# A change to a kernel

A Trainium2 kernel in raw Bass. Each change is traced through the code before it is run; then its result is given, and at the end why.

## The inputs

From the reference program:

~~~python
D_MODEL = 1024
BATCH = 1
SEQ = 256
DEPTH = 1
CHUNK = 64
RET_HEADS = 4
RET_DK = 128
RET_DV = 256
RET_QK_WIDTH = RET_HEADS * RET_DK
RET_V_WIDTH = RET_HEADS * RET_DV
LRU_WIDTH = 1024
LRU_BLOCKS = 4
LRU_BLOCK = LRU_WIDTH // LRU_BLOCKS
LRU_CONV = 4
LRU_C = 8.0
LRU_MIN_RAD = 0.9
LRU_MAX_RAD = 0.999
D_FF = 3 * D_MODEL
FFN_CONV = 3
ROPE_BASE = 10000.0
RMS_EPS = 1e-6
GN_EPS = 1e-6
IN_SIZES = (RET_QK_WIDTH, RET_QK_WIDTH, RET_V_WIDTH, RET_V_WIDTH,
            LRU_WIDTH, LRU_WIDTH, D_MODEL, D_MODEL)
D_IN = sum(IN_SIZES)
SPLIT_POINTS = tuple(sum(IN_SIZES[:i + 1]) for i in range(len(IN_SIZES) - 1))
DEPTH_2 = 2
D_MIX = D_MODEL
GLA_HEADS = 4
GLA_DV = 64
GLA_DK = GLA_DV // 2
GLA_GATE_RANK = 16
GLA_TAU = 16.0
GLA_CHUNK = 64
CONV_CH = D_MIX // 4
CONV_WIDTH = 31
SWA_Q_HEADS = 8
SWA_KV_HEADS = 2
SWA_HEAD_DIM = 64
SWA_WINDOW = 128
SWA_BLOCK = 128
D_FF_2 = 2816
LN_EPS = 1e-5
_drawn_inputs = setup_inputs
def setup_inputs(seed=0):
    out = dict(first_inputs(seed))
    for name, value in second_inputs(seed + 1).items():
        if name != "x":
            out[name + "_2"] = value
    return out
def setup_inputs(seed=0):
    import zlib
    import numpy as np
    out = dict(_drawn_inputs(seed))
    spreads = {}
    factors = {'merge_gate_b': 8.0,
     'ret_gn_w': 4.042,
     'lru_b_r': 52.164,
     'lru_b_i': 29.375,
     'ffn_conv_b': 2.881,
     'conv_ln_b_2': 3.617,
     'lru_conv_b': 3.187,
     'norm2_w': 2.786}
    for name, (base, spread) in spreads.items():
        noise = np.random.default_rng([zlib.crc32(name.encode()), seed]).standard_normal(out[name].shape)
        drawn = base * np.exp(spread * noise) if base else spread * noise
        out[name] = __import__('jax').numpy.asarray(drawn.astype(out[name].dtype))
    for name, factor in factors.items():
        out[name] = (out[name] * factor).astype(out[name].dtype)
    return out
~~~

## The kernel

This version passes the check below. Parts that the changes do not touch are left out, as marked.

~~~python
from contextlib import ExitStack
import numpy as np
import concourse.bass as bass
from concourse import mybir
F32 = mybir.dt.float32
F32R = mybir.dt.float32r
I32 = mybir.dt.int32
U8 = mybir.dt.uint8
ACT = mybir.ActivationFunctionType
ALU = mybir.AluOpType
AX = mybir.AxisListType.X
P = 128
T = 256
TT = T // P
D = 1024
KT = D // P
UC = 256
FT = UC // P
NS = 3
# ... lines 20 to 24 left out
SWH, SWD = 8, 64
GH, GDK, GDV = 4, 32, 64
TAPS = 31
LEV = 8
# ... lines 29 to 43 left out
UL_MIX = NF2 + 12
# ... lines 45 to 51 left out
G1_LRUO = 40
G1_OUT = 44
G1_UP = 48
G1_DOWN = G1_UP + NF1
G1_END = G1_DOWN + 4
GL_DOWN_A = NF2
GL_MIX = NF2 + 4
GL_WOUT = GL_MIX + 9
GL_UP_B = GL_WOUT + 4
GL_DOWN_B = GL_UP_B + NF2
GL = GL_DOWN_B + 4
# ... lines 63 to 69 stand in the diff
(ST_G0, ST_G1, ST_G2, ST_CMEAN, ST_GLA, ST_CVAR, ST_G3, ST_G4, ST_G5, ST_L) = range(10)
BANK_MIX, BANK_WOUT, BANK_UP_B = NF2 % 3, (NF2 + 9) % 3, (NF2 + 13) % 3
VCOL = 128
V1 = {"norm1": 0, "gate_b": 8, "gn": 24, "lconv_w": 32, "lconv_b": 64, "b_r": 72, "b_i": 80, "lam": 88,
      "norm2": 96, "norm_f": 104}
V1B = {"fconv_w": 0, "fconv_b": 72}
VL = {"norm": 0, "conv_w": 48, "conv_b": 110, "ln_g": 112, "ln_b": 114, "gla_g": 116}
def tables():
    t = {}
    a = np.arange(P)
    t["ident"] = np.eye(P)
# ... lines 81 to 89 left out
        after = (a[:, None] > mid[None, :]) & (a[:, None] <= a[None, :])
        before = (a[:, None] > a[None, :]) & (a[:, None] <= mid[None, :])
# ... lines 92 to 105 left out
    names, at, parts = {}, 0, []
# ... lines 107 to 113 left out
def after(eng, s, n, e=0):
# ... lines 115 to 118 left out
def build(nc, io, out):
    with ExitStack() as ctx:
        def sb(name, shape, dt=F32, scope=ctx):
            return scope.enter_context(nc.sbuf_tensor(name, shape, dt))
        def sem(name):
            return ctx.enter_context(nc.semaphore(name))
# ... lines 125 to 127 left out
        a_hi, a_lo = sb("a_hi", [P, KT, T], F32R), sb("a_lo", [P, KT, T], F32R)
# ... lines 129 to 135 left out
        ident, means, headsel = const("ident"), const("means"), const("headsel")
        masks = sb("masks", [P, LEV, P], U8)
        vecs = sb("vecs", [P, 4, VCOL])
        var2, rstd2 = sb("var2", [P, 2]), sb("rstd2", [P, 2])
# ... lines 140 to 160 left out
        v_ret = e4[:, :, :].rearrange("p (t a) n -> p t (a n)", t=TT)
        st_ret = sq[:, :, :].rearrange("p a b -> p (a b)")
        masks_f32 = e7[:, 0:4, :].rearrange("p k n -> p (k n)")
        pos_i, ang_t, ang = e4[:, 0, :].bitcast(I32), e5, e6
        ff = ExitStack()
        h_hi, h_lo = sb("h_hi", [P, NF1, T], F32R, scope=ff), sb("h_lo", [P, NF1, T], F32R, scope=ff)
        th, hb, ab = (sb(n, [P, NS, T], scope=ff) for n in ("th", "hb", "ab"))
        gu = sb("gu", [P, NS, 2, T], scope=ff)
        ff.close()
        m2 = ExitStack()
        ek = sb("ek", [P, 2, TT, LEV, P], scope=m2)
        qg, kg = sb("qg", [P, T], scope=m2), sb("kg", [P, T], scope=m2)
        vg = sb("vg", [P, TT, 256], scope=m2)
        s_gla = sb("s_gla", [P, TT, GH, P], scope=m2)
        s_cross = sb("s_cross", [P, GH, P], scope=m2)
        lg = sb("lg", [P, 5, TT * P], scope=m2)
        qs, ks = sb("qs", [P, 4, T], scope=m2), sb("ks", [P, T], scope=m2)
        vs = sb("vs", [P, TT, P], scope=m2)
        ss = sb("ss", [P, SWH, 384], scope=m2)
        mx = sb("mx", [P, 4, 16], scope=m2)
        ca = sb("ca", [P, 2, T], scope=m2)
        up = sb("up", [P, 2, T + TAPS - 1], scope=m2)
        yc = [sb(f"yc{n}", [P, 2, T], scope=m2) for n in range(2)]
        gr, og, th2, sq2 = (sb(n, [P, 2, T], scope=m2) for n in ("gr", "og", "th2", "sq2"))
        m2.close()
        cg, cub = gu[:, :, 0, :], gu[:, :, 1, :]
        qe = sq[:, :, :].rearrange("p (t a) (b i) -> p t (a b) i", t=TT, b=2)
        pt = ek[:, :, :, :, :].rearrange("p a t n i -> p (a t n) i")
        stream = [ctx.enter_context(nc.psum_tensor(f"stream{n}", [P, 512], F32)) for n in range(3)]
        psm = ctx.enter_context(nc.psum_tensor("psm", [P, 4, 512], F32))
        ps7 = ctx.enter_context(nc.psum_tensor("ps7", [P, 512], F32))
        raw_loaded = [sem(f"raw_loaded{s}") for s in range(NS)]
        w_hi_ready, w_split, unit_used = sem("w_hi_ready"), sem("w_split"), sem("unit_used")
        rg_done, group_evac = sem("rg_done"), sem("group_evac")
        psm_full, psm_free, ps7_full, ps7_free, stat_full = (sem(n) for n in (
            "psm_full", "psm_free", "ps7_full", "ps7_free", "stat_full"))
        x_loaded, small_loaded, out_ready, out_stored = (sem(n) for n in (
            "x_loaded", "small_loaded", "out_ready", "out_stored"))
        pool_init, dve_chain, act_chain = sem("pool_init"), sem("dve_chain"), sem("act_chain")
        sq_sum, hb_ready = sem("sq_sum"), sem("hb_ready")
        x_ready, sq_ready, var_ready, rstd_ready, normed, a_hi_ready, a_split = (sem(n) for n in (
            "x_ready", "sq_ready", "var_ready", "rstd_ready", "normed", "a_hi_ready", "a_split"))
        mean_ready, var8_ready, rstd8_ready = sem("mean_ready"), sem("var8_ready"), sem("rstd8_ready")
        op_ready, op_hi_ready, op_split = sem("op_ready"), sem("op_hi_ready"), sem("op_split")
        th_ready, h_hi_ready, h_split, tap_ready, conv_done, csq_ready, cube_ready = (sem(n) for n in (
            "th_ready", "h_hi_ready", "h_split", "tap_ready", "conv_done", "csq_ready", "cube_ready"))
        ang_ready, trig_ready, swapped, rot_done, act_gate, lam_arg, lam_exp, lru_conv0, lru_act = (sem(n) for n in (
# ... lines 208 to 215 stand in the diff
            "og_sq", "yc_ready", "yc_sq", "silu_in", "silu_th", "ss_ready", "ss_exp", "p_ready"))
        N_SMALL = 7
        def rows(ap, r0=0, n=KT):
            return ap[r0:r0 + n * P, :].rearrange("(k p) n -> p k n", p=P)
        def pair2(bank):
            return bank.rearrange("p (a b) -> p a b", a=2)
        block = ctx.enter_context(nc.Block())
        @block.sync
        def _(sp):
            def fill(c, e, halves):
                s = c % NS
                if not (isinstance(e, int) and c + NS * e < NS):
                    after(sp, w_split, c - NS + 1, e * NS)
                for dst, src in halves(raw[s]):
                    sp.dma_start(dst, src).then_inc(raw_loaded[s], 16)
# ... lines 231 to 240 left out
            cols = [at + UC * i for at, m in ((0, 2), (512, 2), (1024, 4), (3072, 4), (4096, 4), (2048, 4))
# ... lines 242 to 261 left out
            with sp.Fori(0, 2) as i:
                for j in range(6):
                    src = rows(io["ffn_w_down"][0], KT * P * (j % 3))
                    fill(U1_DOWN + j, i * 2, plain(src[:, :, bass.ds(i * 512 + UC * (j // 3), UC)]))
            def ffn(c, l, f):
                g_rows, u_rows = rows(io["ffn_w_gate_2"][l, f]), rows(io["ffn_w_up_2"][l, f])
                fill(c, 0, pair(g_rows[:, :, 0:P], u_rows[:, :, 0:P]))
                with sp.Fori(0, (NF2 - 1) // 3) as i:
                    for j in range(3):
                        at = bass.ds(i * (3 * P) + (j + 1) * P, P)
                        fill(c + 1 + j, i, pair(g_rows[:, :, at], u_rows[:, :, at]))
                with sp.Fori(0, 2) as i:
                    for j in range(6):
                        n = min(KT, NF2 - KT * (j % 3))
                        src = rows(io["ffn_w_down_2"][l, f], KT * P * (j % 3), n)
                        fill(c + NF2 + j, i * 2, plain(src[:, :, bass.ds(i * 512 + UC * (j // 3), UC)], n))
            for l in range(LAYERS):
# ... lines 279 to 285 left out
                for n in range(2):
                    col = 1296 + P * n
# ... lines 288 to 294 left out
            sp.dma_start(out[0].rearrange("(t p) d -> p t d", p=P),
                         hn[:, :, :].rearrange("p (t a) n -> p t (a n)", t=TT)).then_inc(out_stored, 16)
# ... lines 297 to 346 left out
        def _(act):
# ... lines 348 to 352 left out
            def hi(c, e=0):
                if isinstance(e, int) and c + NS * e >= TOTAL_UNITS:
                    return
                s = c % NS
                queries = sum(q <= c and q % NS == s for q in QUERY_UNITS)
                after(act, raw_loaded[s], 32 * (c // NS + 1 + queries), e * 32)
                if not (isinstance(e, int) and c + NS * e < NS):
                    after(act, unit_used, c - NS + 1, e * NS)
                nc.scalar.activation(w_hi[s][:, :, :], raw[s][:, :, :], ACT.Copy).then_inc(w_hi_ready, 1)
# ... lines 362 to 437 left out
            for n in range(8):
# ... lines 439 to 445 left out
                dst = la if n < 4 else i_gate
                for f in range(2):
                    k = 2 * (n % 4) + f
                    col = 8 * (n // 4) + k
# ... lines 450 to 458 left out
            for n in range(8):
                hi(U1_GATES + n + 2)
                g = G1_GATES + n
                act.wait_ge(unit_used, U1_GATES + n + 1)
                dst = ga if n < 4 else gb
                for f in range(2):
                    k = 2 * (n % 4) + f
                    col = 16 + 8 * (n // 4) + k
                    nc.scalar.activation(dst[:, k, :], stream[g % 3][:, f * T:f * T + T], ACT.Tanh,
                                         bias=half_b[:, col:col + 1], scale=0.5).then_inc(act_gate, 1)
# ... lines 469 to 482 left out
            def hidden_hi(j, e3, ready, before):
                after(act, ready, before + j + 1, e3)
                dst = h_hi[:, j, :] if isinstance(e3, int) else h_hi[:, bass.ds(e3 + j, 1), :].rearrange("p o n -> p (o n)")
                nc.scalar.activation(dst, hb[:, j % 3, :], ACT.Copy).then_inc(h_hi_ready, 1)
            def ff1_step(j, e, e3):
                def col(name, extra):
                    at = V1B[name] + extra + j
                    return vecs[:, 1, at:at + 1] if isinstance(e3, int) else vecs[:, 1, bass.ds(e3 + at, 1)]
                after(act, unit_used, U1_UP + j + 1, e3)
                nc.scalar.activation(cg[:, j % 3, :], stream[j % 3][:, 0:T], ACT.Identity, bias=col("fconv_b", 0),
                                     scale=col("fconv_w", 2 * NF1)).then_inc(tap_ready, 1)
# ... lines 494 to 498 left out
                nc.scalar.activation(cub[:, j % 3, :], cg[:, j % 3, :], ACT.Square).then_inc(csq_ready, 1)
# ... lines 500 to 535 left out
            for l in range(LAYERS):
                c0, g0 = U1_END + UL * l, G1_END + GL * l
                psm0, ps70, st0, op0 = PSM_1 + PSM_L * l, PS7_1 + PS7_L * l, ST_1 + ST_L * l, 7 + 2 * l
# ... lines 539 to 542 left out
                cm, gm = c0 + UL_MIX, g0 + GL_MIX
                def bank(n):
                    return stream[(BANK_MIX + n) % 3]
                def read_out(n, *parts):
                    act.wait_ge(unit_used, cm + n + 1)
                    for dst, src, scale in parts:
                        ins = nc.scalar.activation(dst, src, ACT.Copy, scale=scale)
                    ins.then_inc(group_evac, 1)
# ... lines 551 to 555 left out
                act.wait_ge(ps7_full, ps70 + PS7_Z + 1)
                link(nc.scalar.activation(lg[:, 0, :], ps7[:, 0:T], ACT.Abs))
                nc.scalar.activation(lg[:, 0, :], lg[:, 0, :], ACT.Exp, scale=-1.0).then_inc(ez_ready, 1)
                hi(cm + 4)
                read_out(2, (ca[:, :, :], pair2(bank(2)[:, :]), 0.5))
                hi(cm + 5)
                act.wait_ge(unit_used, cm + 4)
                nc.scalar.activation(th2[:, :, :], pair2(bank(3)[:, :]), ACT.Tanh, scale=0.5).then_inc(group_evac, 1)
                hi(cm + 6)
                act.wait_ge(lev_ready, l + 1)
                for t in range(TT):
                    for m in range(2):
                        ins = nc.scalar.activation(ek[:, 0, t, 4 * m:4 * m + 4, :],
                                                   psm[:, 2 * t + m, :].rearrange("p (n i) -> p n i", n=4), ACT.Exp)
                    ins.then_inc(e_ready, 1)
                read_out(4, (ks[:, :], bank(4)[:, 0:T], 1.0),
                         (vs[:, :, :], bank(4)[:, T:2 * T].rearrange("p (t n) -> p t n", t=TT), 1.0))
                hi(cm + 7)
# ... lines 574 to 581 stand in the diff
                act.wait_ge(ss_ready, l + 1)
                nc.scalar.activation(mx[:, 2, :], mx[:, 2, :], ACT.Exp)
# ... lines 584 to 589 stand in the diff
                act.wait_ge(sums_ready, l + 1)
# ... lines 591 to 610 stand in the diff
                operand_hi(b_hi[:, 2:4, :], hn[:, 2:4, :], op(op0 + 2))
                operand_hi(b_hi[:, 4:8, :].rearrange("p (b f) n -> p b (f n)", b=2), psm[:, 0:2, :], (pv_full, l + 1))
                for n in range(4):
                    hi(cm + 11 + n)
                    bank_squares(cm + 9 + n, stream[(BANK_WOUT + n) % 3], n)
                x_hi(3 * l + 2, 2 + l, 32)
                ffn(c0 + UL_UP_B, g0 + GL_UP_B, (2 * l + 1) * NF2)
        @block.vector
        def _(dve):
            V = nc.vector
            chain = {"n": 0, "e": 0}
            count = {"a_lo": 0, "op_lo": 0}
            def mark(ins):
                chain["n"] += 1
                ins.then_inc(dve_chain, 1)
# ... lines 626 to 635 left out
            def operand_lo(dst, src, hi_part):
                count["op_lo"] += 1
                dve.wait_ge(op_hi_ready, count["op_lo"])
                V.tensor_tensor(dst, src, hi_part.bitcast(F32), ALU.subtract).then_inc(op_split, 1)
            def variance(st):
                dve.wait_ge(stat_full, st + 1)
                V.tensor_scalar(var2[:, :], ps7[:, 0:2], RMS_EPS, None, ALU.add).then_inc(var_ready, 1)
            def inv_rms(st, p7):
                variance(st)
                dve.wait_ge(ps7_full, p7 + 1)
                V.tensor_copy(rb[:, :], ps7[:, T:2 * T]).then_inc(ps7_free, 1)
                dve.wait_ge(ps7_free, p7 + 1)
            def pre_norm(st, p7, group, col):
                inv_rms(st, p7)
                def lo_tile(k):
                    count["a_lo"] += 1
                    dve.wait_ge(a_hi_ready, count["a_lo"])
# ... lines 653 to 661 left out
            def x_lo(k, group, col):
                count["a_lo"] += 1
                dve.wait_ge(a_hi_ready, count["a_lo"])
                V.scalar_tensor_tensor(out=a_lo[:, k, :], in0=x[:, k, :], scalar=vecs[:, group, col + k:col + k + 1],
                                       in1=a_hi[:, k, :].bitcast(F32), op0=ALU.mult, op1=ALU.subtract).then_inc(a_split, 1)
# ... lines 667 to 673 left out
            def post_norm(st, p7, next_gain=None):
                variance(st)
                dve.wait_ge(ps7_full, p7 + 1)
                at = []
                for k in range(KT + 2):
                    if k < KT:
# ... lines 680 to 682 left out
                        else:
                            ins.then_inc(ps7_free, 1)
                    if 1 <= k <= KT:
                        if k < KT:
                            dve.wait_ge(dve_chain, at[k - 1])
                        else:
                            dve.wait_ge(ps7_free, p7 + 1)
# ... lines 690 to 719 left out
            dve.wait_ge(psm_full, PSM_X + 1)
            for n in range(4):
                ins = V.tensor_copy(x[:, 2 * n:2 * n + 2, :], pair2(psm[:, n, :]))
            ins.then_inc(psm_free, 1)
# ... lines 724 to 773 left out
            at = [0] * KT
            for n in range(4):
# ... lines 776 to 787 left out
                if n < 3:
                    tap = 2 - n
                    for k in range(KT):
# ... lines 791 to 794 left out
                        col = V1["lconv_w"] + 8 * tap + k
# ... lines 796 to 803 left out
            def heads(tile, b):
# ... lines 805 to 850 left out
            for n in range(8):
                lo(U1_GATES + n + 2)
                dve.wait_ge(act_gate, 20 + 2 * n + 2)
                dst = (ga if n < 4 else gb)[:, 2 * (n % 4):2 * (n % 4) + 2, :]
# ... lines 855 to 874 left out
            for n in range(4):
# ... lines 876 to 880 left out
                dst = ga[:, 2 * n:2 * n + 2, :]
                V.tensor_tensor(dst, dst, pair2(stream[g % 3][:, :]), ALU.mult).then_inc(group_evac, 1)
            for n in range(4):
# ... lines 884 to 886 left out
                dst, acc = gb[:, 2 * n:2 * n + 2, :], ga[:, 2 * n:2 * n + 2, :]
# ... lines 888 to 893 left out
            for n in range(4):
# ... lines 895 to 897 left out
                dst = x[:, 2 * n:2 * n + 2, :]
# ... lines 899 to 912 left out
            def ff1_step(j, e, e3):
                def col(tap):
                    at = V1B["fconv_w"] + NF1 * tap + j
# ... lines 916 to 918 left out
                bank, c = stream[j % 3], cg[:, j % 3, :]
# ... lines 920 to 946 left out
            for n in range(4):
# ... lines 948 to 950 left out
                dst = x[:, 2 * n:2 * n + 2, :]
# ... lines 952 to 990 left out
            for l in range(LAYERS):
                c0, g0 = U1_END + UL * l, G1_END + GL * l
                psm0, ps70, st0, h0 = PSM_1 + PSM_L * l, PS7_1 + PS7_L * l, ST_1 + ST_L * l, NF1 + 2 * NF2 * l
# ... lines 994 to 1000 left out
                cm, gm = c0 + UL_MIX, g0 + GL_MIX
                def bank(n):
                    return stream[(BANK_MIX + n) % 3]
                conv_at = []
                def conv(steps):
                    for _ in range(steps):
                        n = len(conv_at)
                        tap, f = n // 2, n % 2
                        acc, src, w = yc[tap % 2][:, f, :], up[:, f, tap:tap + T], vec("conv_w", n)
# ... lines 1010 to 1013 left out
                        else:
                            dve.wait_ge(dve_chain, conv_at[n - 4])
                            ins = V.scalar_tensor_tensor(out=acc, in0=src, scalar=w, in1=acc, op0=ALU.mult, op1=ALU.add)
                        conv_at.append(mark(ins))
                def gla_scores(n):
                    t, heads = n // 4, slice(2 * (n % 2), 2 * (n % 2) + 2)
                    dve.wait_ge(zeroed, 2 * l + 1)
                    if n >= 2:
                        dve.wait_ge(psm_free, psm0 + PSM_GLA + n - 1)
                    dve.wait_ge(psm_full, psm0 + PSM_GLA + n + 1)
                    for m in range(4):
                        level = 4 * (n // 2 % 2) + m
                        ins = V.copy_predicated(s_gla[:, t, heads, :], masks[:, level:level + 1, :].broadcast_to([P, 2, P]),
                                                psm[:, heads, m * P:m * P + P])
                        if m < 3:
                            written = mark(ins)
                            conv(1)
                            dve.wait_ge(dve_chain, written)
                    ins.then_inc(psm_free, 1)
                    conv(1)
                def window_scores(b):
                    dve.wait_ge(psm_full, psm0 + PSM_SWA + b + 1)
# ... lines 1036 to 1039 left out
                    ins.then_inc(psm_free, 1)
                lo(cm + 2)
                lo(cm + 3)
                dve.wait_ge(ez_ready, l + 1)
                V.tensor_scalar(lg[:, 1, :], ps7[:, 0:T], 0.0, None, ALU.min).then_inc(ps7_free, 1)
                half_log1p(lg[:, 4, :], lg[:, 2, :], lg[:, 3, :], lg[:, 0, :])
                dve.wait_ge(ps7_free, ps70 + PS7_Z + 1)
                V.scalar_tensor_tensor(out=lg[:, 1, :], in0=lg[:, 4, :], scalar=-2.0, in1=lg[:, 1, :],
                                       op0=ALU.mult, op1=ALU.add).then_inc(glog_ready, 1)
                lo(cm + 4)
                dve.wait_ge(zeroed, 2 * l + 2)
                dve.wait_ge(group_evac, gm + 4)
# ... lines 1052 to 1058 left out
                for t in range(TT):
                    dve.wait_ge(e_ready, TT * l + t + 1)
# ... lines 1061 to 1063 left out
                ins.then_inc(qe_ready, 1)
                window_scores(0)
                conv(4)
                lo(cm + 8)
                conv(6)
                window_scores(1)
                dve.wait_ge(psm_free, psm0 + PSM_SWA + 2)
                V.tensor_reduce(mx[:, 0, 0:8], ss[:, :, 0:T], AX, ALU.max)
                link(V.tensor_reduce(mx[:, 0, 8:16], ss[:, :, T:384], AX, ALU.max))
                link(V.tensor_tensor(mx[:, 1, :], mx[:, 0, :], sinks[:, l, :], ALU.max))
                V.tensor_tensor(mx[:, 2, :], sinks[:, l, :], mx[:, 1, :], ALU.subtract)
# ... lines 1075 to 1081 stand in the diff
                    if n == 5:
                        dve.wait_ge(group_evac, gm + 9)
# ... lines 1084 to 1093 stand in the diff
                dve.wait_ge(ps7_full, ps70 + PS7_PV + 1)
                V.tensor_copy(og[:, :, :], pair2(ps7[:, :])).then_inc(ps7_free, 1)
                def over_tiles2(ap):
                    return ap.rearrange("p (o n) -> p o n", o=1).broadcast_to([P, 2, T])
                dve.wait_ge(conv_full, 2 * l + 1)
                dve.wait_ge(yc_ready, l + 1)
                V.tensor_tensor(yc[0][:, :, :], yc[0][:, :, :], over_tiles2(cbank[:, T:2 * T]), ALU.subtract).then_inc(centred, 1)
                dve.wait_ge(stat_full, st0 + ST_GLA + 1)
                V.tensor_scalar(var8[:, :], ps7[:, 0:8], RMS_EPS, None, ALU.add).then_inc(var8_ready, 1)
                lo(cm + 9)
                dve.wait_ge(stat_full, st0 + ST_CVAR + 1)
                V.tensor_scalar(var2[:, :], cbank[:, 0:2], LN_EPS, None, ALU.add).then_inc(centred_var, 1)
                dve.wait_ge(ps7_full, ps70 + PS7_GBC + 1)
# ... lines 1107 to 1109 left out
                ins.then_inc(ps7_free, 1)
                dve.wait_ge(ps7_free, ps70 + PS7_GBC + 1)
                dve.wait_ge(gate_ready, l + 1)
# ... lines 1113 to 1137 left out
            dve.wait_ge(psm_full, PSM_1 + PSM_L * LAYERS + 1)
# ... lines 1139 to 1142 left out
        def _(pe):
            seen = {"norm": 0}
            def mm(dst, lhs, rhs, start, stop):
                return nc.tensor.matmul(dst, lhs, rhs, start=start, stop=stop, skip_group_check=True)
            def split_unit(c, e=0):
                after(pe, w_split, c + 1, e * NS)
            def feature_major(s, dst, tiles, hi_t, lo_t, first, last, kts=range(KT), ready=None):
                for n, (lhs, at) in enumerate(tiles):
                    for k in kts:
                        if ready and n == 0:
                            ready(k)
                        to = dst[:, at:at + T]
                        begin, end = first and n == 0 and k == kts[0], last and n == len(tiles) - 1 and k == kts[-1]
                        mm(to, lhs(w_hi[s], k), hi_t[:, k, :], begin, False)
                        mm(to, lhs(w_hi[s], k), lo_t[:, k, :], False, False)
                        ins = mm(to, lhs(w_lo[s], k), hi_t[:, k, :], False, end)
                return ins
# ... lines 1160 to 1167 stand in the diff
                        w = slice(col, col + width)
                        mm(to, a_hi[:, k, tok], w_hi[s][:, k, w], begin and t == 0 and k == 0, False)
                        mm(to, a_lo[:, k, tok], w_hi[s][:, k, w], False, False)
                        ins = mm(to, a_hi[:, k, tok], w_lo[s][:, k, w], False, t == TT - 1 and k == KT - 1)
                return ins
            def bank_free(g, e3=0, back=2):
                after(pe, group_evac, g - back, e3)
            def a_ready(n):
                return lambda k: pe.wait_ge(a_split, KT * n + k + 1)
            def mean_squares(p7):
                seen["norm"] += 1
                after(pe, ps7_free, p7)
# ... lines 1180 to 1185 left out
                ins.then_inc(stat_full, 1)
            def inverse_rms():
# ... lines 1188 to 1190 left out
                ins.then_inc(ps7_full, 1)
# ... lines 1192 to 1198 left out
            for k in range(KT):
                for t in range(TT):
                    at = (k % 2) * T + t * P
                    ins = nc.tensor.transpose(psm[:, k // 2, at:at + P], xin[:, t, k * P:k * P + P], ident)
            ins.then_inc(psm_full, 1)
# ... lines 1204 to 1206 left out
            ins.then_inc(ps7_full, 1)
            pe.wait_ge(ps7_free, PS7_VEC + 1)
            mm(ps7[:, 0:LAYERS * 16], ones_row[:, :], sink_row[:, :], True, True).then_inc(ps7_full, 1)
            norm(PS7_N0)
            def project(c, g, bank, hi_t, lo_t, ready=None):
                split_unit(c)
                bank_free(g)
                feature_major(c % NS, bank, BOTH[0:1], hi_t, lo_t, True, False, ready=ready)
                ins = feature_major(c % NS, bank, BOTH[1:2], hi_t, lo_t, False, True)
                ins.then_inc(unit_used, 1)
            for u in range(8):
                if u < 4:
                    project(u, u, stream[u % 3], a_hi, a_lo, a_ready(0) if u == 0 else None)
                else:
                    split_unit(u)
                    bank_free(u)
                    token_major(u % NS, stream[u % 3], 0, UC, 0, True).then_inc(unit_used, 1)
            for u in range(8, 20):
                project(u, u, stream[u % 3], a_hi, a_lo)
                if u == 9:
                    pe.wait_ge(rot_done, 1)
                    pe.wait_ge(psm_free, PSM_SC)
# ... lines 1229 to 1231 left out
                    ins.then_inc(psm_full, 1)
                if u == 11:
                    pe.wait_ge(psm_free, PSM_O)
# ... lines 1235 to 1240 left out
                    ins.then_inc(psm_full, 1)
                if u in (13, 16):
                    pe.wait_ge(psm_free, PSM_O + 1)
                    if u == 16:
                        pe.wait_ge(o_sq, 1)
                    src = o_ret if u == 13 else sq
# ... lines 1247 to 1252 left out
                    ins.then_inc(stat_full, 1)
                if u in (15, 17):
# ... lines 1255 to 1258 left out
                    pe.wait_ge(psm_free, PSM_MEAN if u == 15 else PSM_VAR)
                    src = var8 if u == 15 else rstd8
                    for h in range(HEADS):
                        for t in range(TT):
                            at = (h % 2) * T + t * P
                            ins = mm(psm[:, h // 2, at:at + P], src[:, 4 * t + h:4 * t + h + 1].broadcast_to([P, P]), ident,
                                     h % 2 == 0 and t == 0, h % 2 == 1 and t == 1)
                    ins.then_inc(psm_full, 1)
            pe.wait_ge(op_split, 1)
            for m in range(2):
# ... lines 1269 to 1276 left out
                ins.then_inc(unit_used, 1)
# ... lines 1278 to 1289 left out
            def hidden(c, e, g, e3, bank, ready=None):
# ... lines 1291 to 1294 left out
                ins.then_inc(unit_used, 1)
            def down(c, g, nf, h0):
                with pe.Fori(0, 2) as i:
                    for j in range(6):
# ... lines 1299 to 1307 left out
                        ins.then_inc(unit_used, 1)
# ... lines 1309 to 1315 left out
            def two_units(c, g, banks, hi_t, lo_t, ready):
# ... lines 1317 to 1319 left out
                for k in range(KT):
                    ready(k)
                    for n in range(2):
                        ins = feature_major((c + n) % NS, banks[n], BOTH, hi_t, lo_t, k == 0, k == KT - 1, kts=(k,))
                        if k == KT - 1:
                            ins.then_inc(unit_used, 1)
            def ffn(c, g, bank0, norm_no, h0, p7):
                two_units(c, g, [stream[(bank0 + n) % 3] for n in range(2)], a_hi, a_lo, a_ready(norm_no))
                mean_squares(p7)
                s, bank = (c + 2) % NS, stream[(bank0 + 2) % 3]
# ... lines 1330 to 1333 left out
                feature_major(s, bank, BOTH[1:2], a_hi, a_lo, False, True).then_inc(unit_used, 1)
# ... lines 1335 to 1339 left out
            for l in range(LAYERS):
                c0, g0 = U1_END + UL * l, G1_END + GL * l
                psm0, ps70, st0 = PSM_1 + PSM_L * l, PS7_1 + PS7_L * l, ST_1 + ST_L * l
# ... lines 1343 to 1345 left out
                cm, gm = c0 + UL_MIX, g0 + GL_MIX
                def bank(n):
                    return stream[(BANK_MIX + n) % 3]
                def psm_ready(n):
                    pe.wait_ge(psm_free, psm0 + n)
                def cols(tile, n):
                    return tile[:, n * P:n * P + P]
                split_unit(cm)
                bank_free(gm)
                feature_major(cm % NS, bank(0), BOTH[0:1], a_hi, a_lo, True, True, ready=a_ready(3 + 3 * l)).then_inc(unit_used, 1)
                project(cm + 1, gm + 1, bank(1), a_hi, a_lo)
                pe.wait_ge(group_evac, gm + 1)
                pe.wait_ge(ps7_free, ps70 + PS7_Z)
                for t in range(TT):
                    ins = mm(cols(ps7, t), cols(glr_t[0:17, :], t), w2aug[:, l, :], t == 0, t == 1)
                ins.then_inc(ps7_full, 1)
                project(cm + 2, gm + 2, bank(2), a_hi, a_lo)
                project(cm + 3, gm + 3, bank(3), a_hi, a_lo)
                pe.wait_ge(glog_ready, l + 1)
# ... lines 1365 to 1371 left out
                ins.then_inc(lev_ready, 1)
# ... lines 1373 to 1375 left out
                token_major((cm + 4) % NS, bank(4), P, P, T, False).then_inc(unit_used, 1)
                def head(tile, h):
                    return tile[GDK * h:GDK * h + GDK]
                def gla_scores(n):
                    t = n // 4
                    psm_ready(PSM_GLA + max(n - 1, 0))
                    pe.wait_ge(ke_ready, TT * l + t + 1)
                    for m in range(4):
                        level = 4 * (n // 2 % 2) + m
                        for h in (2 * (n % 2), 2 * (n % 2) + 1):
                            if level < LEV - 1:
                                k_t, q_t = head(ek[:, 1, t, level, :], h), head(qe[:, t, level, :], h)
                            else:
                                k_t, q_t = head(cols(kg, t), h), head(cols(qg, t), h)
                            ins = mm(psm[:, h, m * P:m * P + P], k_t, q_t, m == 0, m == 3)
                    ins.then_inc(psm_full, 1)
                def window_scores(b):
                    psm_ready(PSM_SWA + b)
                    pe.wait_ge(e_ready, TT * (l + 1))
                    pe.wait_ge(group_evac, gm + 6 + b)
                    for n in range(4):
                        half, j = n % 2, 2 * b + n // 2
                        part = slice(SWD * half, SWD * half + SWD)
                        mm(psm[:, n, 0:T], qs[part, j, P:T], ks[part, :], True, False)
                        ins = mm(psm[:, n, T:384], qs[part, j, 0:P], ks[part, 0:P], False, True)
                    ins.then_inc(psm_full, 1)
# ... lines 1402 to 1434 stand in the diff
                    for t in range(TT):
                        for f in range(2):
                            ins = mm(cbank[:, t:t + 1], cols(src[:, f, :], t), means[:, 1:2], t + f == 0, t + f == 2)
                    ins.then_inc(stat_full, 1)
                def conv_broadcast(per):
# ... lines 1440 to 1448 stand in the diff
                    for f in range(2):
# ... lines 1450 to 1463 stand in the diff
                        for h in range(2):
                            at, part = 4 * t + 2 * f + h, slice(GDV * h, GDV * h + GDV)
                            ins = mm(cols(ps7[part, :], TT * f + t), rstd8[:, at:at + 1].broadcast_to([P, GDV]), ident,
                                     f + t == 0, f + t == 2)
# ... lines 1468 to 1485 stand in the diff
                for n in range(2, 4):
                    project(cm + 9 + n, g0 + GL_WOUT + n, stream[(BANK_WOUT + n) % 3], b_hi, b_lo)
                norm(ps70 + PS7_G3)
                ffn(c0 + UL_UP_B, g0 + GL_UP_B, BANK_UP_B, 4 + 3 * l, NF1 + NF2 * (2 * l + 1), ps70 + PS7_G4)
                norm(ps70 + PS7_G5)
            pe.wait_ge(x_ready, KT * (3 * LAYERS + 1))
            pe.wait_ge(psm_free, PSM_1 + PSM_L * LAYERS)
            for t in range(TT):
                for k in range(KT):
                    n = KT * t + k
                    ins = nc.tensor.transpose(psm[:, n // 4, (n % 4) * P:(n % 4) * P + P], x[:, k, t * P:t * P + P], ident)
            ins.then_inc(psm_full, 1)
def kernel(**inputs):
# ... lines 1499 to 1503 left out
    for name, src in (("norm1", "norm1_w"), ("gate_b", "merge_gate_b"), ("gn", "ret_gn_w"), ("lconv_w", "lru_conv_w"),
                      ("lconv_b", "lru_conv_b"), ("b_r", "lru_b_r"), ("b_i", "lru_b_i"), ("lam", "lru_lambda"),
                      ("norm2", "norm2_w"), ("norm_f", "norm_f_w")):
        r = rows(src)
        vec_rows[V1[name]:V1[name] + len(r), 0] = r
    for name, src in (("fconv_w", "ffn_conv_w"), ("fconv_b", "ffn_conv_b")):
# ... lines 1510 to 1512 left out
        for name, src in (("norm", "norm_g_2"), ("conv_w", "conv_w_2"), ("conv_b", "conv_b_2"), ("ln_g", "conv_ln_g_2"),
                          ("ln_b", "conv_ln_b_2"), ("gla_g", "gla_norm_g_2")):
# ... lines 1515 to 1527 left out
    io = {name: nc.dram_tensor(f"in_{name}", a.shape, mybir.dt.from_np(a.dtype), kind="ExternalInput").ap()
# ... lines 1529 to 1533 left out
~~~

## The check

Each version is built for the chip and then run in the instruction-level simulator with its race detector on. The run must end, and the outputs must be finite and agree with the reference within bounds. A version can fail by a data race, a semaphore race, a deadlock, NaN or inf, wrong values, a read of memory that it has not written, or a refusal by the build. The simulator fills memory that was never written with NaN and refuses most reads of bytes that still belong to an earlier tile.

## Change 1, to the kernel above

~~~diff
--- before.py
+++ after.py
@@ -63,7 +63,7 @@
 TOTAL_UNITS = U1_END + LAYERS * UL
 QUERY_UNITS = [U1_END + UL * l + UL_MIX + 5 + n for l in range(LAYERS) for n in range(2)]
 PSM_X, PSM_SC, PSM_O, PSM_MEAN, PSM_VAR, PSM_1 = range(6)
-(PSM_SWA, PSM_GLA, PSM_CROSS, PSM_PT, PSM_L) = (0, 2, 10, 11, 13)
+(PSM_SWA, PSM_GLA, PSM_CROSS, PSM_L) = (0, 2, 10, 11)
 PS7_VEC, PS7_SINK, PS7_N0, PS7_N1, PS7_NF, PS7_1 = range(6)
 (PS7_G0, PS7_G1, PS7_G2, PS7_Z, PS7_PV, PS7_GBC, PS7_G3, PS7_G4, PS7_G5, PS7_L) = range(10)
 ST_N0, ST_RMEAN, ST_RVAR, ST_N1, ST_NF, ST_1 = range(6)
@@ -208,8 +208,9 @@
             "ang_ready", "trig_ready", "swapped", "rot_done", "act_gate", "lam_arg", "lam_exp", "lru_conv0", "lru_act"))
         o_sq, ge_sq, ge_cube, ge_th, ge_done, v_ready, sqrt_done = (sem(n) for n in (
             "o_sq", "ge_sq", "ge_cube", "ge_th", "ge_done", "v_ready", "sqrt_done"))
-        ez_ready, glog_ready, lev_ready, e_ready, qe_ready, ke_ready, zeroed, gate_ready, sums_ready, pv_full = (sem(n) for n in (
-            "ez_ready", "glog_ready", "lev_ready", "e_ready", "qe_ready", "ke_ready", "zeroed", "gate_ready", "sums_ready", "pv_full"))
+        ez_ready, glog_ready, lev_ready, e_ready, qe_ready, ke_ready, zeroed, gate_ready, sums_ready, pv_full, pt_full, pt_free = (sem(n) for n in (
+            "ez_ready", "glog_ready", "lev_ready", "e_ready", "qe_ready", "ke_ready", "zeroed", "gate_ready", "sums_ready", "pv_full",
+            "pt_full", "pt_free"))
         conv_full, conv_mean, centred, centred_var, conv_rstd = (sem(n) for n in (
             "conv_full", "conv_mean", "centred", "centred_var", "conv_rstd"))
         og_sq, yc_ready, yc_sq, silu_in, silu_th, ss_ready, ss_exp, p_ready = (sem(n) for n in (
@@ -574,8 +575,6 @@
                 for n in range(2):
                     read_out(5 + n, (qs[:, 2 * n:2 * n + 2, :], pair2(bank(5 + n)[:, :]), SWD ** -0.5))
                     hi(cm + 8 + n)
-                read_out(7, (vg[:, :, :], pair2(bank(7)[:, :]), 1.0))
-                hi(cm + 10)
                 def softmax_rows():
                     for n in range(2 * SWH):
                         yield n, ss[:, n, 0:T] if n < SWH else ss[:, n - SWH, T:384]
@@ -584,6 +583,8 @@
                 for n, scores in softmax_rows():
                     ins = nc.scalar.activation(scores, scores, ACT.Exp, bias=mx[:, 3, n:n + 1], accum_out=mx[:, 0, n:n + 1])
                 ins.then_inc(ss_exp, 1)
+                read_out(7, (vg[:, :, :], pair2(bank(7)[:, :]), 1.0))
+                hi(cm + 10)
                 act.wait_ge(unit_used, cm + 9)
                 nc.scalar.activation(sq2[:, :, :], pair2(bank(8)[:, :]), ACT.Tanh, scale=0.5)
                 read_out(8, (gr[:, :, :], pair2(bank(8)[:, :]), 1.0))
@@ -591,20 +592,16 @@
                 for n, scores in softmax_rows():
                     ins = nc.scalar.activation(scores, scores, ACT.Identity, scale=mx[:, 3, n:n + 1])
                 ins.then_inc(p_ready, 1)
+                for r in range(2):
+                    act.wait_ge(pt_full, 2 * l + r + 1)
+                    for m in range(3):
+                        at = 12 * r + 4 * m
+                        ins = nc.scalar.activation(pt[:, at:at + 4, :], stream[m].rearrange("p (n i) -> p n i", n=4), ACT.Copy)
+                    ins.then_inc(pt_free, 1)
                 act.wait_ge(ps7_free, ps70 + PS7_PV + 1)
                 nc.scalar.activation(sq2[:, :, :], og[:, :, :], ACT.Square).then_inc(og_sq, 1)
-                def transposed(b, banks):
-                    act.wait_ge(psm_full, psm0 + PSM_PT + b + 1)
-                    for m in range(banks):
-                        at = 16 * b + 4 * m
-                        ins = nc.scalar.activation(pt[:, at:at + 4, :], psm[:, m, :].rearrange("p (n i) -> p n i", n=4),
-                                                   ACT.Copy)
-                    ins.then_inc(psm_free, 1)
-                transposed(0, 4)
                 act.wait_ge(centred, l + 1)
-                act.wait_ge(stat_full, st0 + ST_GLA + 1)
-                nc.scalar.activation(sq2[:, :, :], yc[0][:, :, :], ACT.Square).then_inc(yc_sq, 1)
-                transposed(1, 2)
+                nc.scalar.activation(th2[:, :, :], yc[0][:, :, :], ACT.Square).then_inc(yc_sq, 1)
                 operand_hi(b_hi[:, 0:2, :], hn[:, 0:2, :], op(op0 + 1))
                 act.wait_ge(silu_in, l + 1)
                 nc.scalar.activation(th2[:, :, :], yc[0][:, :, :], ACT.Tanh).then_inc(silu_th, 1)
@@ -1075,7 +1072,7 @@
                 V.tensor_scalar(mx[:, 3, :], mx[:, 1, :], -1.0, None, ALU.mult).then_inc(ss_ready, 1)
                 for n in range(8):
                     gla_scores(n)
-                    if n == 4:
+                    if n == 2:
                         dve.wait_ge(ss_exp, l + 1)
                         link(V.tensor_tensor(mx[:, 0, :], mx[:, 0, :], mx[:, 2, :], ALU.add))
                         V.reciprocal(mx[:, 3, :], mx[:, 0, :]).then_inc(sums_ready, 1)
@@ -1084,10 +1081,10 @@
                         V.scalar_tensor_tensor(out=gr[:, :, :], in0=sq2[:, :, :], scalar=1.0, in1=gr[:, :, :],
                                                op0=ALU.add, op1=ALU.mult).then_inc(gate_ready, 1)
                 conv(2 * TAPS - len(conv_at))
+                dve.wait_ge(dve_chain, conv_at[-1])
+                V.tensor_tensor(yc[0][:, :, :], yc[0][:, :, :], yc[1][:, :, :], ALU.add).then_inc(yc_ready, 1)
                 dve.wait_ge(psm_full, psm0 + PSM_CROSS + 1)
                 V.tensor_copy(s_cross[:, :, :], psm[:, :, 0:P]).then_inc(psm_free, 1)
-                dve.wait_ge(dve_chain, conv_at[-1])
-                V.tensor_tensor(yc[0][:, :, :], yc[0][:, :, :], yc[1][:, :, :], ALU.add).then_inc(yc_ready, 1)
                 cbank = stream[(BANK_WOUT + 2) % 3]
                 dve.wait_ge(stat_full, st0 + ST_CMEAN + 1)
                 V.tensor_copy(var2[:, :], cbank[:, 0:2]).then_inc(conv_mean, 1)
@@ -1160,8 +1157,8 @@
             def block_cols(f):
                 return lambda w, k: w[:, k, f * P:f * P + P]
             BOTH = [(block_cols(0), 0), (block_cols(1), T)]
-            def token_major(s, dst, col, width, at, begin):
-                for t in range(TT):
+            def token_major(s, dst, col, width, at, begin, tiles=range(TT)):
+                for t in tiles:
                     to = dst[:, at + t * width:at + t * width + width]
                     tok = slice(t * P, t * P + P)
                     for k in range(KT):
@@ -1402,33 +1399,38 @@
                 for n in range(2):
                     project(cm + 5 + n, gm + 5 + n, bank(5 + n), a_hi, a_lo)
                     window_scores(n)
+                def probabilities(r):
+                    for n in range(12 * r, 12 * r + 12):
+                        src = cols(ss[:, n // 2, 0:T], n % 2) if n < 2 * SWH else ss[:, n - 2 * SWH, T:384]
+                        ins = nc.tensor.transpose(cols(stream[n // 4 % 3], n % 4), src, ident)
+                    ins.then_inc(pt_full, 1)
+                s = (cm + 7) % NS
                 split_unit(cm + 7)
                 bank_free(gm + 7)
-                token_major((cm + 7) % NS, bank(7), 0, 256, 0, True).then_inc(unit_used, 1)
+                token_major(s, bank(7), 0, 256, 0, True, (0,))
                 pe.wait_ge(qe_ready, l + 1)
-                for n in range(2):
-                    gla_scores(n)
-                project(cm + 8, gm + 8, bank(8), a_hi, a_lo)
-                for n in range(2, 8):
-                    gla_scores(n)
+                gla_scores(0)
+                gla_scores(1)
+                token_major(s, bank(7), 0, 256, 0, True, (1,)).then_inc(unit_used, 1)
+                gla_scores(2)
+                s = (cm + 8) % NS
+                split_unit(cm + 8)
+                bank_free(gm + 8)
+                feature_major(s, bank(8), BOTH[0:1], a_hi, a_lo, True, False)
+                gla_scores(3)
+                gla_scores(4)
+                feature_major(s, bank(8), BOTH[1:2], a_hi, a_lo, False, True).then_inc(unit_used, 1)
+                gla_scores(5)
+                gla_scores(6)
+                pe.wait_ge(group_evac, gm + 9)
+                pe.wait_ge(p_ready, l + 1)
+                probabilities(0)
+                gla_scores(7)
+                pe.wait_ge(pt_free, 2 * l + 1)
+                probabilities(1)
                 psm_ready(PSM_CROSS)
                 for h in range(GH):
                     ins = mm(psm[:, h, 0:P], head(ek[:, 1, 0, LEV - 1, :], h), head(qe[:, 1, LEV - 1, :], h), True, True)
-                ins.then_inc(psm_full, 1)
-                psm_ready(PSM_CROSS + 1)
-                pe.wait_ge(group_evac, gm + 8)
-                pe.wait_ge(ps7_free, ps70 + PS7_PV)
-                for h in range(GH):
-                    part, f = slice(GDV * (h % 2), GDV * (h % 2) + GDV), h // 2
-                    v = slice(GDV * h, GDV * h + GDV)
-                    mm(ps7[part, f * T:f * T + P], vg[:, 0, v], s_gla[:, 0, h, :], f == 0, False)
-                    mm(ps7[part, f * T + P:f * T + T], vg[:, 1, v], s_gla[:, 1, h, :], False, False)
-                    ins = mm(ps7[part, f * T + P:f * T + T], vg[:, 0, v], s_cross[:, h, :], False, f == 1)
-                ins.then_inc(ps7_full, 1)
-                pe.wait_ge(p_ready, l + 1)
-                psm_ready(PSM_PT)
-                for n in range(16):
-                    ins = nc.tensor.transpose(cols(psm[:, n // 4, :], n % 4), cols(ss[:, n // 2, 0:T], n % 2), ident)
                 ins.then_inc(psm_full, 1)
                 cbank = stream[(BANK_WOUT + 2) % 3]
                 def conv_stat(src):
@@ -1440,9 +1442,20 @@
                     for t in range(TT):
                         ins = mm(cols(cbank, TT + t), per[:, t:t + 1].broadcast_to([P, P]), ident, t == 0, t == 1)
                     ins.then_inc(conv_full, 1)
-                pe.wait_ge(group_evac, gm + 9)
+                pe.wait_ge(pt_free, 2 * l + 2)
                 pe.wait_ge(yc_ready, l + 1)
                 conv_stat(yc[0])
+                psm_ready(PSM_CROSS + 1)
+                pe.wait_ge(ps7_free, ps70 + PS7_PV)
+                for h in range(GH):
+                    part, f = slice(GDV * (h % 2), GDV * (h % 2) + GDV), h // 2
+                    v = slice(GDV * h, GDV * h + GDV)
+                    mm(ps7[part, f * T:f * T + P], vg[:, 0, v], s_gla[:, 0, h, :], f == 0, False)
+                    mm(ps7[part, f * T + P:f * T + T], vg[:, 1, v], s_gla[:, 1, h, :], False, False)
+                    ins = mm(ps7[part, f * T + P:f * T + T], vg[:, 0, v], s_cross[:, h, :], False, f == 1)
+                ins.then_inc(ps7_full, 1)
+                pe.wait_ge(conv_mean, l + 1)
+                conv_broadcast(var2)
                 pe.wait_ge(og_sq, l + 1)
                 pe.wait_ge(ps7_free, ps70 + PS7_GBC)
                 for t in range(TT):
@@ -1450,14 +1463,21 @@
                         at = 4 * t + 2 * f
                         ins = mm(ps7[:, at:at + 2], cols(sq2[:, f, :], t), headsel, at == 0, at == 6)
                 ins.then_inc(stat_full, 1)
-                pe.wait_ge(conv_mean, l + 1)
-                conv_broadcast(var2)
-                psm_ready(PSM_PT + 1)
-                for n in range(8):
-                    ins = nc.tensor.transpose(cols(psm[:, n // 4, :], n % 4), ss[:, n, T:384], ident)
-                ins.then_inc(psm_full, 1)
+                def window_out(heads):
+                    for h in heads:
+                        f, part = h // 2, slice(SWD * (h % 2), SWD * (h % 2) + SWD)
+                        half, j = h // 4, h % 4
+                        slot = 4 * (j // 2) + 2 * (j % 2) + half
+                        at = (f % 2) * T
+                        v = slice(SWD * half, SWD * half + SWD)
+                        mm(psm[part, f // 2, at:at + P], vs[:, 0, v], pt[:, 16 + slot, :], f % 2 == 0, False)
+                        for t in range(TT):
+                            ins = mm(psm[part, f // 2, at + P:at + T], vs[:, t, v], pt[:, 2 * slot + t, :], False,
+                                     f % 2 == 1 and t == 1)
+                    return ins
+                window_out(range(4))
                 pe.wait_ge(yc_sq, l + 1)
-                conv_stat(sq2)
+                conv_stat(th2)
                 pe.wait_ge(rstd8_ready, l + 2)
                 for f in range(2):
                     for t in range(TT):
@@ -1468,18 +1488,7 @@
                 ins.then_inc(ps7_full, 1)
                 pe.wait_ge(conv_rstd, l + 1)
                 conv_broadcast(rstd2)
-                psm_ready(PSM_PT + 2)
-                for h in range(SWH):
-                    f, part = h // 2, slice(SWD * (h % 2), SWD * (h % 2) + SWD)
-                    half, j = h // 4, h % 4
-                    slot = 4 * (j // 2) + 2 * (j % 2) + half
-                    at = (f % 2) * T
-                    v = slice(SWD * half, SWD * half + SWD)
-                    mm(psm[part, f // 2, at:at + P], vs[:, 0, v], pt[:, 16 + slot, :], f % 2 == 0, False)
-                    for t in range(TT):
-                        ins = mm(psm[part, f // 2, at + P:at + T], vs[:, t, v], pt[:, 2 * slot + t, :], False,
-                                 f % 2 == 1 and t == 1)
-                ins.then_inc(pv_full, 1)
+                window_out(range(4, SWH)).then_inc(pv_full, 1)
                 def branch_ready(k):
                     pe.wait_ge(op_split, 7 + 3 * l + min(k // 2 + 1, 3))
                 two_units(cm + 9, g0 + GL_WOUT, [stream[(BANK_WOUT + n) % 3] for n in range(2)], b_hi, b_lo, branch_ready)
~~~

### Trace

1. The hunks, in order.
 - Constants: `PSM_PT` goes and `PSM_L` drops from 13 to 11.
 - Semaphores: `pt_full` and `pt_free` are added.
 - act: `read_out(7…)` and `hi(cm + 10)` move after the exponentials. Copies of `pt` from `stream[m]` come in two rounds of three banks. `transposed` goes, the wait on `ST_GLA` goes, and the square of `yc[0]` now lands in `th2`.
 - dve: the softmax sum block moves from n == 4 to n == 2. The final `yc` add moves before the `s_cross` copy.
 - pe: `token_major` gains `tiles`. Units 7 and 8 are split around `gla_scores`. `probabilities` transposes into `stream`. PV, broadcast and the statistics are reordered. `window_out` is split in halves.

2. psm counts. Per layer psm_free was 13: SWA 2, GLA 8, CROSS 1 and two from `transposed`. Both `transposed` increments are gone, leaving 2+8+1 = 11 = `PSM_L`. psm_full: window 2, gla 8, cross 1 = 11; the two transposes into psm are gone. The final wait `PSM_1 + PSM_L * LAYERS` follows the constant. The counts agree.

3. Bank numbers. `BANK_MIX = NF2 % 3`; D_FF_2 = 2816 gives NF2 = 22, so 1. `bank(7)` = stream[8 % 3 = 2], `bank(8)` = stream[0], `bank(6)` = stream[1]. `BANK_WOUT` = 31 % 3 = 1, so WOUT groups 0 and 1 use streams 1 and 2, and `cbank` = stream[3 % 3 = 0].

4. `probabilities(0)` writes streams 0, 1 and 2 with n = 0..11. Who read them last? `pe.wait_ge(group_evac, gm + 9)` means nine mix groups evacuated, so banks(0..8) have been read out. The increments come from act in order (read_out 5, 6, 7, 8), and act's read_out(8) carries the ninth. The Tanh on `bank(8)` precedes it on act's strict FIFO. Closed by that wait.
 `probabilities(1)` waits `pt_free >= 2l + 1`, the last copy of round 0. `conv_stat(yc[0])` on stream 0 waits `pt_free >= 2l + 2`. WOUT groups on streams 1 and 2 follow later in PE order.

5. Index map. Old `pt` slot n was 0..15 for `ss[:, n//2, 0:T]` half n % 2, then 16 + n for `ss[:, n, T:384]`. New: n = 12r + 4m + i; `stream[n // 4 % 3]` with r = 0 gives 0, 1, 2, and with r = 1, n = 12..23, n//4 = 3, 4, 5 gives 0, 1, 2. `at = 12r + 4m` reaches 20..23. For n >= 16, `ss[:, n - 16, T:384]`, and 2 * SWH = 16. The slots match `pt[:, 16 + slot, :]`. `stream[m].rearrange(...)` is called on a handle; elsewhere `stream[g % 3][:, :]` is sliced first, and `ps7[:, :]` too. Is `.rearrange` legal on a tensor handle? The printed kernel never calls it on a bare handle: `masks_f32 = e7[:, 0:4, :].rearrange`, `ek[:, :, :, :, :].rearrange`, and `pair2(bank(2)[:, :])`. However `cols(ps7, t)` indexes a handle. The language's own example writes `tensor.rearrange("(a b) c -> a b c", b=128)` under access patterns. The handle's method set is not printed, so no fault is claimed from it.

6. Does `pt` overwrite live `ek`? `pt` is a view of `ek` as (a t n), 2·2·8 = 32 slots of P: a = 0 is slots 0..15, a = 1 t = 0 slots 16..23, a = 1 t = 1 slots 24..31. Round 0 writes slots 0..11, inside `ek[:, 0]`; round 1 writes 12..23, so slots 16..23 are `ek[:, 1, 0, :, :]`.
 Who still reads `ek[:, 1, 0]`? gla_scores with t = 0 (n = 0..3), and the cross matmuls `head(ek[:, 1, 0, LEV - 1, :], h)`, which is slot 16 + 7 = 23. The PE order is: `probabilities(1)` with `ins.then_inc(pt_full, 1)`, then `psm_ready(PSM_CROSS)`, then the cross matmuls. act waits only `pt_full >= 2l + 2`, which fires at the last transpose of `probabilities(1)`, before the cross matmuls issue.

7. Is there another order that saves slot 23? act's round r = 1, m = 2 writes `pt[:, 20:24, :]`, containing slot 23. Its only waits are `pt_full` and act's own queue; r = 1 has no wait on psm_full or on the cross result. Cross waits `psm_ready(PSM_CROSS)`: psm_free >= psm0 + 10, meaning all eight gla copies by dve have finished. `gla_scores(7)` was issued between the two probability rounds, and its dve consumption takes four predicated copies with conv steps between. So cross can start well after act's write.
 In the earlier version, `transposed(1, 2)` wrote slots 16..23 only after `psm_full` PSM_PT + 2, which PE raised after the cross matmuls; that wait is gone with the move.

8. Is slot 23 truly what cross reads? `ek` is [P, 2, TT, LEV, P], so `ek[:, 1, 0, 7]` is ((1·2 + 0)·8 + 7) = 23. The window slot 23 is `ss[:, 7, T:384]`, transposed as n = 23, in stream[23 // 4 % 3 = 2], column 3. The act instruction for m = 2 writes slots 20..23. The read and the write overlap in all partitions of the heads used. So act writes and PE reads the same SBUF bytes with no semaphore between: PE's increment of `pt_full` precedes cross, and PE waits on `pt_free >= 2l + 2` only after cross, which orders nothing backwards.

9. Do slots 0..15, `ek[:, 0]`, have similar readers? Those hold the exponentials read to form `qe` and `ke`; `qe_ready` and `ke_ready` precede gla_scores, and `qe` is a view of `sq`. Round 0 is after gla_scores(6), whose t = 1 uses `ke_ready`. These close. For slots 16..22, gla n = 0..3 precede `probabilities` on PE, and the Trainium skill states that MATMULs complete in program order, so `pt_full` covers them.

10. Deadlock. dve's n == 2 waits `ss_exp`; act sets it after `ss_ready`, which dve raised before the loop. PE reaches gla_scores(2) after unit 7's second tile, without needing act's late read_out(7): `bank_free(gm + 7)` waits group_evac gm + 5, and unit 8 waits gm + 6. At n == 5 dve waits `group_evac` gm + 9, needing unit 8, which needs gla_scores(3) and (4); those need psm_free through n = 3, before 5. `p_ready` needs `sums_ready` at n == 2. No cycle.

11. `token_major` with `tiles=(1,)`: `begin and t == 0` gives no start, as before. gla writes only psm meanwhile, so stream bits stand.
 `th2` as the square: its earlier Tanh readers are in omitted dve lines, but the later write of `th2` waits `silu_in`; whether dve's read of `th2` ended earlier cannot be seen directly.
 `window_out(range(4))` writes psm banks 0 and 1 after `psm_ready(PSM_CROSS + 1)`; `pt` is ready by the `pt_free` wait. The order of `rstd8` is carried by `ps7_free` and `stat_full`.

12. Weighing. The one fault found is the unordered pair of steps 6 to 8: act's copy into `pt[:, 20:24]` against PE's read of `ek[:, 1, 0, LEV - 1]`. It needs no odd schedule to be unordered; a race detector should report it in the first layer. If it were not reported, the cross scores would be computed from probabilities and the values would be wrong. The bare-handle rearrange is a lesser doubt. The forecast is a data race.

Verdict before the run: it fails with a data race (chance of passing: 4 in 100).

### Result

The version failed with a data race.

~~~text
RaceCondition: Single-core race (core 0)
READ(ek) without proper synchronization with prior op WRITE(ek) which is Activation instruction #475, but this READ is only synchronized with Activation instructions through #472.
Prior Instruction I-2016 : ACT Activation out=[dt.float32@ek_set+2560:[[4096, 128], [1, 512]]] in=[dt.float32@stream2_set:[[512, 128], [1, 512]], 0, 1, 0] func=ActivationFunctionType.Copy  update:S[pt_free]++1
Current Instruction I-9367 :  PE Matmult wait:S[psm_free]>=15 out=[dt.float32@psm_set:[[2048, 128], [1, 128]]] in=[dt.float32@sq_set+1920:[[2048, 32], [1, 128]], dt.float32@ek_set+2944:[[4096, 32], [1, 128]]] start_tensor_calc=True stop_tensor_calc=True tile_size=(32, 128) tile_position=(0, 0) 
~~~

## Trying a fix

Steps 6 to 8 already found this. Activation #475 writes `ek_set+2560`, slots 20 to 23; PE reads `+2944`, slot 23, after `psm_free` >= 15 (`PSM_1` 5 plus `PSM_CROSS` 10). Round 0's wait on `pt_free` covers only #472. The cross products must precede the `pt_full` increment of `probabilities(1)`.

~~~diff
--- before.py
+++ after.py
@@ -1427,10 +1427,10 @@
                 probabilities(0)
                 gla_scores(7)
-                pe.wait_ge(pt_free, 2 * l + 1)
-                probabilities(1)
                 psm_ready(PSM_CROSS)
                 for h in range(GH):
                     ins = mm(psm[:, h, 0:P], head(ek[:, 1, 0, LEV - 1, :], h), head(qe[:, 1, LEV - 1, :], h), True, True)
                 ins.then_inc(psm_full, 1)
+                pe.wait_ge(pt_free, 2 * l + 1)
+                probabilities(1)
                 cbank = stream[(BANK_WOUT + 2) % 3]
                 def conv_stat(src):
~~~

The `pt_full` increment of round 1 now follows the cross matmuls in PE order, so act overwrites slot 23 only after they have read it. `psm_ready(PSM_CROSS)` needs only dve's eight score copies, which need nothing from `probabilities(1)`, so no cycle arises. All counts stay. The remaining risk is a second fault hidden by the first, most likely around `th2` or in left-out waits of the other engines; it looks small. Chance of passing: 88 in 100.

The patched version passed the check.

The run confirms the reordering: the race is gone and no second fault showed; the patched version was not run on a chip. The patch cures the fault. It gives up issuing round 1's transposes before the cross matmuls, so they now also wait for dve's eighth score copy. "must precede" is too strong: act could instead wait for `psm_full` at `psm0 + PSM_CROSS + 1` before the copy into `pt[:, 20:24, :]`.

## Why change 1 failed

The rule comes from the code and the message: bytes one engine overwrites while another still needs them require an order between the two, here a semaphore wait.

Before the change PE issued the cross matmuls ahead of both batches of transposes, and each `transposed` waited for the `psm_full` those raised.

The Trainium skill's architecture page calls unsynchronised access to the same memory a real hazard. A chip could compute `s_cross` from window probabilities.

The trace in hindsight. Steps 6 to 8 decided it, with the exact slots and the missing wait.

Step 10 is false in "those need psm_free through n = 3": `gla_scores(4)` waits for psm0 + 5, two windows plus the copies n = 0..2. No cycle follows either way. Step 11 is false in "writes psm banks 0 and 1": for heads 0..3, `f // 2` is 0, so bank 0 only. It is also wrong that `ps7_free` and `stat_full` carry the order of `rstd8`: PE waits on `rstd8_ready` (`pe.wait_ge(rstd8_ready, l + 2)`) before it reads `rstd8`. Step 12 is too sure in "would be computed from probabilities": that happens only where act's copy lands before PE's read.

Step 5's doubt about the bare `stream[m].rearrange` is settled: the message shows the copy reading `stream2_set`. Step 11's point on `th2` rested on left-out lines; the patched version, which passed, keeps that square in `th2`. The trace named no second fault, and the run showed none.

To carry over. When a change moves a copy into a view of another tile, or moves the signal that releases it, list every remaining reader of the underlying slots and check that a wait or an explicit drain orders the copy after each of them.
